# A change to a kernel

A Trainium2 kernel in raw Bass. Each change is traced through the code before it is run; then its result is given, and at the end why.

## The inputs

From the reference program:

~~~python
D_MODEL = 1024
BATCH = 1
SEQ = 256
DEPTH = 4
GRID_W = 64
CTX_LEN = 256
N_MIXERS = 3
N_A = (DEPTH + 2) // 3
N_B = (DEPTH + 1) // 3
N_C = DEPTH // 3
D_FF = 2816
FFN_CONV = 3
A_HEADS = 16
A_KV_HEADS = 4
A_HEAD_DIM = 64
A_WINDOW = 128
A_BLOCK = 128
ROPE_BASE = 10000.0
B_HEADS = 8
B_HEAD_DIM = 128
B_CONV = 3
B_CHUNK = 64
C_HEADS = 4
C_KEY_DIM = 128
C_VAL_DIM = 256
C_GATE_RANK = 16
C_GATE_TAU = 16.0
C_CHUNK = 64
NORM_EPS = 1e-5
DN_ALPHA = (2 * DEPTH) ** 0.25
DN_BETA = (8 * DEPTH) ** -0.25
kernel_name = 'hybrid_interleaved_swa_gdn_gla_prefix_dit'
~~~

The reference program's inputs, by name, type and shape:

~~~text
x: float32 [1, 256, 1024]
c: float32 [1, 1024]
ctx: float32 [1, 256, 1024]
c_ctx: float32 [1024]
ada_w: float32 [4, 1024, 6144]
ada_b: float32 [4, 6144]
ln_g: float32 [4, 2, 1024]
ln_b: float32 [4, 2, 1024]
ffn_w_up: float32 [4, 1024, 5632]
ffn_conv_w: float32 [4, 3, 2816]
ffn_conv_b: float32 [4, 2816]
ffn_w_down: float32 [4, 2816, 1024]
attn_w_qkv: float32 [2, 1024, 1536]
attn_sink: float32 [2, 16]
attn_w_o: float32 [2, 1024, 1024]
gdn_w_in: float32 [1, 1024, 4128]
gdn_conv_w: float32 [1, 3, 3072]
gdn_a_log: float32 [1, 2, 8]
gdn_dt_bias: float32 [1, 2, 8]
gdn_norm_w: float32 [1, 128]
gdn_w_o: float32 [1, 1024, 1024]
gla_w_in: float32 [1, 1024, 3104]
gla_w_gate2: float32 [1, 2, 16, 512]
gla_gate_b: float32 [1, 2, 512]
gla_norm_w: float32 [1, 256]
gla_w_o: float32 [1, 1024, 1024]
~~~

## The kernel

This version passes the check below. Parts that the changes do not touch are left out, as marked.

~~~python
from contextlib import ExitStack, contextmanager
import numpy as np
import concourse.bass as bass
from concourse import mybir
ALU = mybir.AluOpType
ACT = mybir.ActivationFunctionType
AX = mybir.AxisListType
F32 = mybir.dt.float32
F32R = mybir.dt.float32r
U8 = mybir.dt.uint8
P = 128
D = 1024
KT = D // P
CTX = 256
SEQ = 256
TOK = CTX + SEQ
TT = TOK // P
DEPTH = 4
LAYERS = 4
D_FF = 2816
FT = D_FF // P
EPS = 1e-5
ALPHA = (2 * DEPTH) ** 0.25
MOD = 6 * KT
UNIT = KT * 256
PIECE = UNIT // 4
ADA_N = 512
ADA_BLOCKS = 6 * D // ADA_N
ADA_UNITS = 2 * ADA_BLOCKS
ADA_FIRST = 2 * (2 * D // ADA_N)
ADA_SLOTS = 6
NEG = -1e30
A_HEADS, A_KV, A_HD = 16, 4, 64
A_Q = A_HEADS * A_HD
A_SCALE = A_HD ** -0.5
GRID_W = 64
B_HEADS, B_HD = 8, 128
B_TAIL = 4 * B_HEADS
C_HEADS, C_KD, C_VD, C_RANK, C_TAU = 4, 128, 256, 16, 16.0
C_TAIL = 2 * C_RANK
C_K = C_HEADS * C_KD
LEVELS = (1, 2, 4, 8, 16, 32, 64)
NL = len(LEVELS)
ADAB = lambda l, j: (l // 2) * P + (l % 2) * MOD + j
LNG = lambda l, w, t: 2 * P + (l * 2 + w) * KT + t
LNB = lambda l, w, t: 2 * P + 64 + (l * 2 + w) * KT + t
CONVW = lambda l, tap: 3 * P + (l * 3 + tap) * FT
CONVB = lambda l: 3 * P + DEPTH * 3 * FT + l * FT
CVEC = 3 * P + DEPTH * 4 * FT
GDNCW = lambda tap: 6 * P + tap * 24
GDNNW = 6 * P + 72
GLANW = 6 * P + 73
ROWT = 7
ROWS = (96, 96, 128, 128, 128, 112, 75)
STAT = ((4, 5), (0, 1))
K_ID, K_ONE, K_MEAN, K_TRI, K_TRIB, K_STR, K_STRB, K_ROT, K_AM = [P * i for i in range(9)]
K_COS = K_AM + 2 * P
K_SIN = K_COS + SEQ
K_COL = K_SIN + SEQ
K_SEL = K_COL + 4
K_N = K_SEL + 2
# ... lines 62 to 98 left out
    def __init__(self, eng, own, gate):
        self.eng, self.own, self.gate = eng, own, gate
        self.at, self.turn = {}, None
    def skip(self, sem, n=1):
        k = sem.name
        self.at[k] = self.at.get(k, 0) + n
    def next(self, sem, n=1):
        self.skip(sem, n)
        v = self.at[sem.name]
        return v if self.turn is None else v + self.turn[0] * self.turn[1][sem.name]
    def step(self):
        self.skip(self.own)
        return 1
    def count(self):
        return self.next(self.own, 0)
    def stand(self):
        if self.turn is not None:
            self.eng.sem_inc(self.gate, 1)
    @contextmanager
    def loop(self, n, per):
        per = {s.name: k for s, k in per.items()}
        before = dict(self.at)
        with self.eng.Fori(0, n) as i:
            self.turn = (i, per)
            yield i
            self.turn = None
        moved = {k: v - before.get(k, 0) for k, v in self.at.items() if v != before.get(k, 0)}
        assert moved == per, (self.own.name, moved, per)
        for k, v in per.items():
            self.at[k] += (n - 1) * v
def build(nc, a, out):
    with ExitStack() as ctx:
        top = [nc.sbuf_base + (-nc.sbuf_base) % 64]
        def sb(name, shape, dt=F32, at=None):
            size = int(np.prod(shape[1:])) * (1 if dt == U8 else 4)
            if at is None:
                at = top[0]
                top[0] += (size + 63) // 64 * 64
            assert at + size <= nc.sbuf_usable_end, (name, at + size)
            return nc.alloc_sbuf_tensor_at(name, shape, dt, offset=at)
        sem = lambda n: ctx.enter_context(nc.semaphore(n))
        banks = ctx.enter_context(nc.psum_tensor("bank", [P, 8, 512], F32))
        bank = [banks[:, i, :] for i in range(8)]
# ... lines 142 to 215 left out
        cF = sb("cF", [P, 2, TOK], at=LN0 + 2 * K4)
        cb = sb("cb", [P, 2, TOK], at=LN0 + 4 * K4)
# ... lines 218 to 222 left out
        cel = sb("cel", [P, C_HEADS, TT], at=LN0 + 6 * K4 + 1536)
# ... lines 224 to 313 left out
        cb_ready = sem("cumulated_copied")
        dx_ready = sem("exponents_ready")
        f_ready = sem("factors_ready")
        qf_ready = sem("factored_queries_ready")
        kf_ready = sem("factored_keys_ready")
        lv_ready = sem("level_product_ready")
        lv_used = sem("level_product_read")
        el_ready = sem("tile_decay_ready")
# ... lines 322 to 324 left out
        own = {e: sem(f"{e}_step") for e in ("sp", "act", "pe", "dve", "pool")}
# ... lines 326 to 342 left out
        KIND = ["attn", "gdn", "gla", "attn"]
# ... lines 344 to 357 left out
        def _(eng):
            sp = Engine(eng, own["sp"], gates["sp"])
            unit = [0]
            def load(src, ks=KT, shared=False):
                s = unit[0] % 2
                if unit[0] >= 2:
                    eng.wait_ge(w_split, sp.next(w_split, 3 if shared else 4))
                    sp.stand()
                    if shared:
                        eng.wait_ge(w_fourth, sp.next(w_fourth))
                        sp.stand()
                dst = w_raw[:, s, :].rearrange("p (k n) -> p k n", k=ks)
                eng.dma_start(dst, src).then_inc(w_loaded[s], 16)
                unit[0] += 1
            def load_ada(n):
                if n >= ADA_FIRST + 2:
                    eng.wait_ge(ada_done, sp.next(ada_done))
                src = ada_half(0, n % 2, slice(n // 2 * ADA_N, (n // 2 + 1) * ADA_N))
                eng.dma_start(k4(ada_w[:, n % 2, :]), src).then_inc(ada_loaded[n % 2], 16)
# ... lines 377 to 399 left out
            for l in range(LAYERS):
# ... lines 401 to 441 left out
                S = last(l)
# ... lines 443 to 463 left out
        def _(eng):
# ... lines 465 to 482 left out
            def new_x(l, w):
                for t in range(KT):
                    eng.wait_ge(uhi_ready, pool.next(uhi_ready))
                    T = toks(l)
                    eng.tensor_scalar(x[:, t, T], x[:, t, T], vec[:, LNG(l, w, t):LNG(l, w, t) + 1],
                                      vec[:, LNB(l, w, t):LNB(l, w, t) + 1], ALU.mult, ALU.add).then_inc(x_ready, 1)
            def delta_net():
                masks = [(K_TRI, K_STR), (K_TRIB, K_STRB)]
                wide = lambda k: con[:, k:k + P].unsqueeze(1).to_broadcast([P, 4, P])
                eng.wait_ge(sm_a, pool.next(sm_a, 6))
                for s in range(TT):
                    for hg in range(2):
                        if (s, hg) != (0, 0):
                            eng.wait_ge(s_done, pool.next(s_done, 2))
                        for d in range(2):
                            Dm, NLm = bt[d][0], bt[d][3]
                            eng.wait_ge(dt_ready, pool.next(dt_ready))
                            eng.tensor_tensor(NLm[:], Dm[:], wide(masks[d][1]), ALU.mult).then_inc(pds_ready, 1)
                        for d in range(2):
                            Dm, AT = bt[d][0], bt[d][2]
                            eng.tensor_tensor(AT[:], Dm[:], wide(masks[d][0]), ALU.mult).then_inc(pat_ready, 1)
                        for d in range(2):
                            tl = s if d == 0 else s ^ 1
                            E = bt[d][1]
                            eng.wait_ge(e_ready, pool.next(e_ready))
                            eng.tensor_tensor(E[:], E[:], bq[:, hg * 4:hg * 4 + 4, tl * P:(tl + 1) * P], ALU.mult).then_inc(qd_ready, 1)
                eng.wait_ge(s_done, pool.next(s_done, 2))
            def linear_attention():
                for d in range(2):
                    for n in range(C_HEADS * (NL + 2)):
# ... lines 513 to 522 left out
                        F = cF[:, n % 2, :]
# ... lines 524 to 557 left out
        def _(eng):
            act = Engine(eng, own["act"], gates["act"])
            def make_u(l_aff, w, l):
                S = toks(l)
                for t in range(KT):
# ... lines 563 to 571 left out
                    eng.wait_ge(act.own, act.count())
                    eng.activation(u_hi[:, t, S], u32[:, t % 2, S], ACT.Copy).then_inc(uhi_ready, 1)
            first_u = [0]
            def attention(l):
                slot, T = l // 3, toks(l)
                qts = range(T.start // P, TT)
                for n in range(5):
                    eng.wait_ge(w_done, act.next(w_done, 4))
                    for m in range(2):
                        b = bank[(n % 2) * 2 + m]
                        dst, S = (aq[:, 2 * n + m, T], T) if n < 4 else (ak[:, m, :], slice(0, TOK))
                        eng.activation(dst, b[:, S], ACT.Copy).then_inc(q_copied, 1)
                act.skip(w_done, 4)
                eng.wait_ge(rope_done, act.next(rope_done, 10))
# ... lines 586 to 593 left out
                for i in range(len(pairs) + 4):
                    if i < len(pairs):
                        NK = keys(pairs[i][1]) * P
                        es = ast[:, 2, i % 4, :]
                        eng.wait_ge(nm_ready, act.next(nm_ready))
                        eng.activation(es, es, ACT.Exp).then_inc(act.own, act.step())
                        for m in range(2):
                            ins = eng.activation(ap_[:, i % 3, m, 0:NK], bank[2 * (i % 2) + m][:, 0:NK], ACT.Exp, scale=A_SCALE,
                                                 bias=ast[:, 1, i % 4, m:m + 1], accum_out=ast[:, 3, i % 4, m:m + 1])
                        ins.then_inc(exp_done, 1)
                    if 0 <= i - 2 < len(pairs):
                        j = i - 2
                        NK = keys(pairs[j][1]) * P
                        if j >= 3:
                            eng.wait_ge(pv_done, pv0 + (j - 3) // 2 + 1)
                        eng.wait_ge(pt_ready, act.next(pt_ready))
                        eng.activation(apt[:, j % 3, :, 0:NK], banks[:, 4:6, 0:NK], ACT.Copy).then_inc(pts_ready, 1)
                    if i >= 5 and i % 2 == 1:
                        e = (i - 5) // 2
                        t, q = pairs[2 * e]
                        eng.wait_ge(pv_done, pv0 + e + 1)
                        eng.activation(u_hi[:, t, q * P:(q + 2) * P], bank[6][:, 0:256], ACT.Copy).then_inc(oh_ready, 1)
                act.skip(pv_done, len(pairs) // 2)
            def tail_hi():
                eng.wait_ge(tail_loaded, act.next(tail_loaded, 16))
                eng.activation(tw_hi[:], tw[:], ACT.Copy).then_inc(tail_h, 1)
            def delta_net():
                tail_hi()
                for n in range(13):
                    if n < 12:
# ... lines 624 to 626 left out
                        for m in range(2):
                            j = 2 * n + m
                            eng.activation(bc[:, m, :], bank[(n % 2) * 2 + m][:], ACT.Identity,
                                           scale=vec[:, GDNCW(1) + j:GDNCW(1) + j + 1]).then_inc(conv_c, 1)
                        for m in range(2):
                            j = 2 * n + m
# ... lines 633 to 643 left out
                    if n < 8:
                        eng.wait_ge(act.own, act.count())
                        for m in range(2):
                            j = 2 * n + m
# ... lines 648 to 652 left out
                eng.wait_ge(sm_a, act.next(sm_a))
                eng.activation(b_e[:], b_ax[:], ACT.Exp, scale=-1.0).then_inc(act.own, act.step())
                eng.activation(gdp[:, 0, :], gdp[:, 0, :], ACT.Exp).then_inc(act.own, act.step())
                eng.wait_ge(act.own, act.count())
                eng.activation(b_ln[:], b_e[:], ACT.Ln, bias=1.0).then_inc(act.own, act.step())
                eng.activation(b_beta[:], b_beta[:], ACT.Sigmoid).then_inc(sm_b, 1)
                eng.wait_ge(sm_a, act.next(sm_a, 2))
                eng.activation(b_negc[:], b_ngc[:], ACT.Exp, scale=-1.0).then_inc(act.own, act.step())
                eng.activation(b_kd[:], b_kd[:], ACT.Exp).then_inc(act.own, act.step())
                eng.activation(b_egl[:], bank[5][:, 64:128].rearrange("p (t h) -> p t h", t=TT), ACT.Exp).then_inc(sm_b, 1)
                def identities(d):
                    eye = ident.unsqueeze(1).to_broadcast([P, 4, P])
                    eng.activation(bt[d][4][:], eye, ACT.Copy).then_inc(act.own, act.step())
                    eng.activation(bt[d][5][:], eye, ACT.Copy).then_inc(eye_ready, 1)
                eng.wait_ge(sm_a, 6)
                for d in range(2):
                    identities(d)
                for s in range(TT):
                    for hg in range(2):
                        for d in range(2):
                            Dm, E, AT, NLm, Tm, TTm, Am = bt[d]
                            A_, B_, C_ = (bank[3 * d + k] for k in range(3))
                            if (s, hg) != (0, 0):
                                eng.wait_ge(s_done, act.next(s_done))
                            eng.wait_ge(d0_ready, act.next(d0_ready))
                            eng.activation(E[:].rearrange("p a b -> p (a b)"), A_[:], ACT.Exp).then_inc(e_ready, 1)
                            eng.wait_ge(dm_ready, act.next(dm_ready))
                            eng.activation(Dm[:], Dm[:], ACT.Exp).then_inc(dt_ready, 1)
                        for lv in range(1, NL):
                            for d in range(2):
                                eng.wait_ge(a_ready, act.next(a_ready))
                                eng.activation(bt[d][6][:].rearrange("p a b -> p (a b)"), bank[3 * d][:], ACT.Copy).then_inc(am_ready, 1)
                        for d in range(2):
                            if (s, hg) != (TT - 1, 1):
# ... lines 687 to 689 left out
            def linear_attention():
                eng.wait_ge(tail_loaded, act.next(tail_loaded, 16))
                eng.activation(tw_hi[:], ctw[:], ACT.Copy).then_inc(tail_h, 1)
                for n in range(8):
                    eng.wait_ge(w_done, act.next(w_done, 4))
# ... lines 695 to 704 left out
                for i in range(8):
                    r = clg[:, i % 3, :]
                    if i >= 3:
                        eng.wait_ge(la_ready, act.next(la_ready))
                    eng.wait_ge(lg_ready, act.next(lg_ready))
                    eng.activation(r, bank[i % 4][:], ACT.Abs).then_inc(act.own, act.step())
                    eng.wait_ge(act.own, act.count())
                    eng.activation(r, r, ACT.Exp, scale=-1.0).then_inc(act.own, act.step())
                    eng.wait_ge(act.own, act.count())
                    eng.activation(r, r, ACT.Ln, bias=1.0).then_inc(l1_ready, 1)
                eng.wait_ge(la_ready, act.next(la_ready, 3))
                for d in range(2):
                    for n in range(C_HEADS * (NL + 2)):
                        h, v = divmod(n, NL + 2)
                        B, F = cb[:, h % 2, :], cF[:, n % 2, :]
                        if v == 0:
                            eng.wait_ge(cum_ready, act.next(cum_ready))
                            if (d, h) > (0, 1):
                                eng.wait_ge(act.own, act.count())
                            eng.activation(B, bank[2 + h % 2][:], ACT.Copy, scale=1.0 / C_TAU).then_inc(cb_ready, 1)
                            eng.wait_ge(cb_ready, act.next(cb_ready))
                            end = B.rearrange("p (t n) -> p t n", t=TT)[:, :, (P - 1) * (1 - d)]
                            if h == 0 and d == 1:
                                eng.wait_ge(s_done, act.next(s_done, 2 * TT))
                                eng.wait_ge(st_upd, act.next(st_upd, 2 * TT))
                            eng.activation(cel[:, h, :], end, ACT.Exp).then_inc(el_ready, 1)
                        eng.wait_ge(dx_ready, act.next(dx_ready))
                        eng.activation(F, B if v == 0 else F, ACT.Exp).then_inc(f_ready, 1)
                        if v == 0:
                            eng.wait_ge(f_ready, act.next(f_ready))
                        else:
                            act.skip(f_ready)
                eng.wait_ge(s_done, act.next(s_done, 2 * TT))
                eng.wait_ge(st_upd, act.next(st_upd, 2 * TT))
            def head_finish(o, gate, heads, dim):
                for i in range(len(heads) + 2):
                    if 0 <= i - 1 < len(heads):
                        j = i - 1
                        if j >= 2:
                            eng.wait_ge(og_ready, act.next(og_ready))
                        eng.wait_ge(ss_ready, act.next(ss_ready))
                        eng.activation(sq[:, j % 2, :], bank[4 + j % 2][:], ACT.Sqrt, bias=con[:, K_COL + 2:K_COL + 3],
                                       scale=1.0 / dim).then_inc(rt_ready, 1)
                    if i < len(heads):
                        for m, t in enumerate(heads[i]):
                            eng.activation(sq[:, 2 + m, :], o[:, t, :], ACT.Square).then_inc(sq_ready, 1)
                    if i - 2 >= 0:
                        for t in heads[i - 2]:
                            eng.wait_ge(og2_ready, act.next(og2_ready))
                            eng.activation(u_hi[:, t, :], o[:, t, :], ACT.Copy).then_inc(oh_ready, 1)
                eng.wait_ge(og_ready, act.next(og_ready, 2))
            def load_ada(l, slot, c):
                eng.dma_start(k4(ada_w[:, slot, :]), ada_half(l, slot, bass.ds(c, ADA_N))).then_inc(ada_loaded[slot], 16)
            def norm_stats(l, w):
                S = toks(l)
                for t in range(KT):
                    eng.wait_ge(c_ready, act.next(c_ready))
                    if t >= 4:
                        eng.wait_ge(sq_used, act.next(sq_used))
                    eng.activation(sq[:, t % 4, S], x[:, t, S], ACT.Square).then_inc(sq_ready, 1)
                act.skip(sq_used, 3)
                eng.wait_ge(act.own, act.count())
                eng.activation(warm[:], con[:, K_COL:K_COL + 1], ACT.Sqrt).then_inc(act.own, act.step())
                eng.wait_ge(var_ready, act.next(var_ready))
                eng.activation(rstd[:, S], bank[STAT[w][1]][:, S], ACT.Sqrt, bias=con[:, K_COL:K_COL + 1]).then_inc(std_ready, 1)
# ... lines 770 to 775 left out
            for l in range(LAYERS):
                T = toks(l)
# ... lines 778 to 801 left out
                def up_pair(i, load):
# ... lines 803 to 806 left out
                    for m in range(2):
                        f = i * 2 + m
                        eng.activation(cv[:, m, T], bank[m][:, T], ACT.Identity,
                                       bias=vec[:, bass.ds(f + CONVB(l), 1)],
                                       scale=vec[:, bass.ds(f + CONVW(l, 1), 1)]).then_inc(conv_c, 1)
                    if load:
                        eng.wait_ge(ada_done, act.next(ada_done))
# ... lines 814 to 832 left out
                def g_hi(slot, gf, wait):
                    if wait:
                        eng.wait_ge(w_done, act.next(w_done, 2))
                        act.stand()
                    eng.activation(gs_hi[:, slot, T], gf, ACT.Copy).then_inc(gs_h, 1)
                eng.wait_ge(g_done, act.next(g_done, 2))
                act.skip(g_done, -2)
# ... lines 840 to 852 left out
        def _(eng):
            pe = Engine(eng, own["pe"], gates["pe"])
            ada_n = [0]
            def piece(q, shared):
                if shared and q == 3:
                    eng.wait_ge(w_fourth, pe.next(w_fourth))
                else:
                    eng.wait_ge(w_split, pe.next(w_split))
                pe.stand()
            def column_unit(hi, lo, banks, T, first=None, shared=False):
                for q in range(4):
                    piece(q, shared)
                    for k in (2 * q, 2 * q + 1):
                        if first:
                            first(k)
                        for m in range(2):
                            c = (k % 2) * 256 + m * P
                            for n, (w, v) in enumerate(((w_hi, lo), (w_lo, hi), (w_hi, hi))):
                                mm = eng.matmul(bank[banks[m]][:, T], w[:, q, c:c + P], v[:, k, T],
                                                start=(k == 0 and n == 0), stop=(k == KT - 1 and n == 2))
                    mm.then_inc(w_done, 1)
            def token_unit(banks):
                for q in range(4):
                    eng.wait_ge(w_split, pe.next(w_split))
                    for k in (2 * q, 2 * q + 1):
                        for t in range(TT):
                            c = (k % 2) * 256
                            for n, (w, v) in enumerate(((w_hi, u_lo), (w_lo, u_hi), (w_hi, u_hi))):
                                mm = eng.matmul(bank[banks[t]][:, 0:256], v[:, k, t * P:(t + 1) * P], w[:, q, c:c + 256],
                                                start=(k == 0 and n == 0), stop=(k == KT - 1 and n == 2))
                    mm.then_inc(w_done, 1)
            def attention(l):
                slot, T = l // 3, toks(l)
                qts = range(T.start // P, TT)
                def rotate(t, src):
                    if t >= 2:
                        eng.wait_ge(rot_used, pe.next(rot_used))
                    eng.matmul(bank[4 + t % 2][:, 0:SEQ], con[:, K_ROT:K_ROT + P], src, start=True, stop=True).then_inc(rot_ready, 1)
# ... lines 891 to 905 left out
                for i in range(len(pairs) + 4):
                    if i < len(pairs):
                        t, qt = pairs[i]
                        NK = keys(qt) * P
# ... lines 910 to 956 left out
            def tail_unit():
                eng.wait_ge(tail_ready, pe.next(tail_ready))
                for t in range(TT):
                    for k in range(KT):
                        for n, (w, v) in enumerate(((tw_hi, u_lo), (tw_lo, u_hi), (tw_hi, u_hi))):
                            mm = eng.matmul(bank[6][:, t * 32:(t + 1) * 32], v[:, k, t * P:(t + 1) * P], w[:, k, :],
                                            start=(k == 0 and n == 0), stop=(k == KT - 1 and n == 2))
                mm.then_inc(tail_done, 1)
            def head_finish(heads):
                for i, tiles in enumerate(heads):
                    if i >= 2:
                        eng.wait_ge(rt_ready, pe.next(rt_ready))
                    for m, t in enumerate(tiles):
                        eng.wait_ge(sq_ready, pe.next(sq_ready))
                        mm = eng.matmul(bank[4 + i % 2][:], ones, sq[:, 2 + m, :], start=(m == 0), stop=(m == len(tiles) - 1))
                    mm.then_inc(ss_ready, 1)
                eng.wait_ge(rt_ready, pe.next(rt_ready, 2))
            def linear_attention():
# ... lines 975 to 990 left out
                token_unit((4, 5, 6, 7))
                eng.wait_ge(v_ready, pe.next(v_ready, 8))
                eng.wait_ge(w2_loaded, pe.next(w2_loaded, 48))
                for i in range(8):
                    t, z = divmod(i, 2)
                    if i >= 4:
                        eng.wait_ge(la_ready, pe.next(la_ready))
                    eng.matmul(bank[i % 4][:], clow[:, t * P:(t + 1) * P], cw2[:, z * C_K:(z + 1) * C_K],
                               start=True, stop=True).then_inc(lg_ready, 1)
                eng.wait_ge(la_ready, pe.next(la_ready, 4))
                def cumulate(d, h):
                    k = (K_TRI, K_TRIB)[d]
                    if (d, h) > (0, 1):
                        eng.wait_ge(cb_ready, pe.next(cb_ready))
                    for t in range(TT):
                        mm = eng.matmul(bank[2 + h % 2][:, t * P:(t + 1) * P], cla[:, t, d * C_K + h * C_KD:d * C_K + (h + 1) * C_KD],
                                        con[:, k:k + P], start=True, stop=True)
                    mm.then_inc(cum_ready, 1)
                cumulate(0, 0)
                for d in range(2):
                    for n in range(C_HEADS * (NL + 2)):
                        h, v = divmod(n, NL + 2)
                        if v == 0 and (d, h) != (1, C_HEADS - 1):
                            cumulate(*((d, h + 1) if h + 1 < C_HEADS else (1, 0)))
                        if (d, n) >= (0, 2):
                            eng.wait_ge(lv_used, pe.next(lv_used))
                        eng.wait_ge(qf_ready, pe.next(qf_ready))
                        if v >= 2:
                            eng.wait_ge(kf_ready, pe.next(kf_ready))
                        for t in range(TT):
                            tk = slice(t * P, (t + 1) * P)
# ... lines 1022 to 1040 left out
                                o = bank[4 + hp][:, j * P:(j + 1) * P]
                                eng.matmul(o, cS[:, h, z * P:(z + 1) * P], cqe[:, h, tk], start=True, stop=False)
                                mm = eng.matmul(o, cvt[:, tl, h * C_VD + z * P:h * C_VD + (z + 1) * P], cAT[:, h, tk], start=False, stop=True)
                            mm.then_inc(od_ready, 1)
                            for j in range(2):
                                h = 2 * hp + j
                                mm = eng.matmul(bank[6 + hp][:, j * C_VD:(j + 1) * C_VD], ckl[:, h, tl, :], cvt[:, tl, h * C_VD:(h + 1) * C_VD],
                                                start=True, stop=True)
                            mm.then_inc(s_done, 1)
                eng.wait_ge(st_upd, pe.next(st_upd, 2))
                eng.wait_ge(bo_ready, pe.next(bo_ready, 2))
                eng.wait_ge(lv_used, pe.next(lv_used, 2))
                eng.wait_ge(cb_ready, pe.next(cb_ready, 2))
            def delta_net():
                for n in range(16 + 2):
                    if n < 16:
                        if 2 <= n < 14:
                            eng.wait_ge(conv_done, pe.next(conv_done, 2))
                        elif n >= 14:
                            eng.wait_ge(gate_done, pe.next(gate_done, 2))
                        column_unit(u_hi, u_lo, (0, 1) if n % 2 == 0 else (2, 3), slice(0, TOK), first=u_tile if n == 0 else None)
                    if 1 <= n <= 8:
                        for m in range(2):
                            if n >= 2:
                                eng.wait_ge(rt_ready, pe.next(rt_ready))
# ... lines 1066 to 1169 left out
            def ada_unit(h, ring, slot, loaded):
                eng.wait_ge(loaded, pe.next(loaded, 16))
                pe.stand()
                for j in range(4):
                    mm = eng.matmul(bank[7][32 * j:32 * j + 32, :], sT[:, 4 * h + j, :], ring[:, slot, j * ADA_N:(j + 1) * ADA_N],
                                    start=(h == 0), stop=(h == 1))
                mm.then_inc(ada_done, 1)
            def ada_turn(n, b=6):
                eng.wait_ge(ada_copied, pe.next(ada_copied))
                pe.stand()
                for m in range(4):
                    j = n * 4 + m
                    dst = bank[b][:, j * 2:j * 2 + 2] if isinstance(n, int) else bank[b][:, bass.ds(j * 2, 2)]
                    mm = eng.matmul(dst, arow[:, m * P:(m + 1) * P], con[:, K_SEL:K_SEL + 2], start=True, stop=True)
                mm.then_inc(ada_turned, 1)
            def mean_sum(l, w, t):
                eng.wait_ge(r_ready, pe.next(r_ready))
                S = toks(l)
                mm = eng.matmul(bank[STAT[w][0]][:, S], meanw, x[:, t, S], start=(t == 0), stop=(t == KT - 1))
                if t == KT - 1:
                    mm.then_inc(mean_ready, 1)
            def variance_sums(l, w):
                S = toks(l)
                var = bank[STAT[w][1]][:, S]
                for t in range(KT):
                    eng.wait_ge(sq_ready, pe.next(sq_ready))
                    mm = eng.matmul(var, meanw, sq[:, t % 4, S], start=(t == 0), stop=(t == KT - 1))
                    mm.then_inc(var_ready if t == KT - 1 else sq_used, 1)
            def u_tile(k):
                if k not in seen:
                    seen.add(k)
                    eng.wait_ge(u_ready, pe.next(u_ready))
            seen = set()
            eng.wait_ge(s_con, pe.next(s_con, 16 * 18))
            for t in range(ROWT):
                R = ROWS[t]
# ... lines 1206 to 1220 left out
            for l in range(LAYERS):
                T = toks(l)
# ... lines 1223 to 1248 left out
                def up_pair(i, first=None):
                    column_unit(u_hi, u_lo, (0, 1), T, first=first, shared=last(l) and first is None)
                    if more:
                        ada_turn(i)
                        ada_unit(0, ada_w, 0, ada_loaded[0])
                    eng.wait_ge(g_done, pe.next(g_done, 2))
                    pe.stand()
                    column_unit(u_hi, u_lo, (2, 3), T, shared=last(l))
                    if more:
                        ada_unit(1, ada_w, 1, ada_loaded[1])
                    eng.wait_ge(conv_done, pe.next(conv_done, 2))
                    pe.stand()
# ... lines 1261 to 1300 left out
        def _(eng):
            dve = Engine(eng, own["dve"], gates["dve"])
            def mod_add(l, j0, j1, src):
                b = vec[:, ADAB(l, j0):ADAB(l, j1)].unsqueeze(2).to_broadcast([P, j1 - j0, 2])
                return eng.tensor_tensor(mod[:, l, j0:j1], src.rearrange("p (j s) -> p j s", s=2), b, ALU.add)
            def modulation(l, parts=range(6), add=True):
                if add:
                    J = slice(parts[0] * KT, (parts[-1] + 1) * KT)
# ... lines 1309 to 1331 left out
            def u_low(l, t):
                S = toks(l)
                eng.wait_ge(uhi_ready, dve.next(uhi_ready))
                eng.tensor_tensor(u_lo[:, t, S], u32[:, t % 2, S], u_hi[:, t, S].bitcast(F32), ALU.subtract).then_inc(u_ready, 1)
            def residual(l, w, t, b):
                for s in seqs(l):
                    ins = eng.scalar_tensor_tensor(x[:, t, half(s)], bank[b][:, half(s)], gat[:, l, w, t, s:s + 1],
                                                   x[:, t, half(s)], ALU.mult, ALU.add)
                    if s == 1:
                        ins.then_inc(r_ready, 1)
            def ada_copy(first=False):
                eng.wait_ge(ada_done, dve.next(ada_done, 2))
                dve.stand()
                if not first:
                    eng.wait_ge(ada_turned, dve.next(ada_turned))
                    dve.stand()
                eng.tensor_copy(arow[:], bank[7][:]).then_inc(ada_copied, 1)
            def attention(l):
# ... lines 1350 to 1365 left out
                for i in range(len(pairs) + 5):
                    if i >= 6 and i % 2 == 0:
                        e = (i - 6) // 2
                        t, q = pairs[2 * e]
                        S = slice(q * P, (q + 2) * P)
# ... lines 1371 to 1382 left out
                    if 0 <= i - 1 < len(pairs):
                        j = i - 1
                        es, total, rec = (ast[:, k, j % 4, :] for k in (2, 3, 4))
                        NK = keys(pairs[j][1]) * P
# ... lines 1387 to 1405 left out
            def tail_low():
                eng.wait_ge(tail_h, dve.next(tail_h))
                eng.tensor_tensor(tw_lo[:], tw[:], tw_hi[:].bitcast(F32), ALU.subtract).then_inc(tail_ready, 1)
            def conv(cb, b, w0, w2, S):
                v3 = lambda t, lo, hi: t.rearrange("p (s n) -> p s n", s=2)[:, S[0]:S[-1] + 1, lo:hi]
                eng.scalar_tensor_tensor(v3(cb, 1, 256), v3(b, 0, 255), w0, v3(cb, 1, 256), ALU.mult, ALU.add).then_inc(dve.own, dve.step())
                eng.wait_ge(dve.own, dve.count())
                eng.scalar_tensor_tensor(v3(cb, 0, 255), v3(b, 1, 256), w2, v3(cb, 0, 255), ALU.mult, ALU.add).then_inc(conv_done, 1)
            def delta_net():
# ... lines 1415 to 1442 left out
                eng.memset(bS[:], 0.0).then_inc(dve.own, dve.step())
                eng.wait_ge(dve.own, dve.count())
                eng.scalar_tensor_tensor(b_ax[:], b_x[:], -1.0, b_x[:], ALU.mult, ALU.max).then_inc(sm_a, 1)
                eng.wait_ge(sm_b, dve.next(sm_b))
                eng.scalar_tensor_tensor(b_g[:], b_x[:], 0.0, b_ln[:], ALU.max, ALU.add).then_inc(dve.own, dve.step())
                eng.wait_ge(dve.own, dve.count())
                ea = gdp[:, 0, :].unsqueeze(1).to_broadcast([P, TT, H2])
                eng.tensor_tensor(b_g[:], b_g[:], ea, ALU.mult).then_inc(dve.own, dve.step())
                eng.wait_ge(dve.own, dve.count())
                eng.tensor_scalar(b_g[:], b_g[:], -1.0, None, ALU.mult).then_inc(sm_a, 1)
                eng.tensor_scalar(b_nbeta[:], b_beta[:], -1.0, None, ALU.mult).then_inc(dve.own, dve.step())
                eng.wait_ge(gc_ready, dve.next(gc_ready))
                v4 = lambda t: t.rearrange("p (t h) -> p t h", t=TT)
                eng.tensor_scalar(b_ngc[:], v4(bank[5][:, 0:64]), -1.0, None, ALU.mult).then_inc(dve.own, dve.step())
                eng.wait_ge(dve.own, dve.count())
                eng.tensor_tensor(b_kd[:], v4(bank[5][:, 64:128]), b_ngc[:], ALU.add).then_inc(sm_a, 1)
                eng.wait_ge(sm_b, dve.next(sm_b))
                eng.tensor_scalar(b_negc[:], b_negc[:], -1.0, None, ALU.mult).then_inc(sm_a, 3)
                dve.skip(sm_a, 6)
                for s in range(TT):
                    for hg in range(2):
# ... lines 1464 to 1493 left out
                        for d in range(2):
                            AT = bt[d][2]
# ... lines 1496 to 1547 left out
            def linear_attention():
                eng.memset(cw2[:], 0.0).then_inc(dve.own, dve.step())
                eng.memset(clow[32:33, :], 1.0).then_inc(w2_zero, 1)
                eng.wait_ge(tail_h, dve.next(tail_h))
                eng.tensor_tensor(tw_lo[:], ctw[:], tw_hi[:].bitcast(F32), ALU.subtract).then_inc(tail_ready, 1)
                eng.wait_ge(tail_done, dve.next(tail_done))
                eng.tensor_copy(clt[:], bank[6][:, 0:TT * C_TAIL]).then_inc(low_copied, 1)
# ... lines 1555 to 1561 left out
                        eng.tensor_copy(clow[0:C_TAIL, :], bank[7][0:C_TAIL, :]).then_inc(low_ready, 1)
                for i in range(8):
                    t, z = divmod(i, 2)
                    eng.wait_ge(l1_ready, dve.next(l1_ready))
                    eng.scalar_tensor_tensor(cla[:, t, z * C_K:(z + 1) * C_K], bank[i % 4][:], 0.0, clg[:, i % 3, :],
                                             ALU.min, ALU.subtract).then_inc(la_ready, 1)
                stages = C_HEADS * (NL + 2)
                for d in range(2):
                    eng.memset(cS[:], 0.0).then_inc(dve.own, dve.step())
                    for n in range(stages + 2):
                        if n < stages:
                            h, v = divmod(n, NL + 2)
                            B, F = cb[:, h % 2, :], cF[:, n % 2, :]
                            if (d, n) >= (0, 2):
                                eng.wait_ge(qf_ready, dve.next(qf_ready))
                                if (n - 2) % (NL + 2) >= 2:
                                    eng.wait_ge(kf_ready, dve.next(kf_ready))
                            if v == 0:
                                eng.wait_ge(cb_ready, dve.next(cb_ready))
                                eng.sem_inc(dx_ready, 1)
                            elif v == 1:
                                q = lambda t: t.rearrange("p (t n) -> p t n", t=TT)
                                c = (P - 1) * (1 - d)
                                eng.tensor_tensor(q(F), q(B)[:, :, c:c + 1].to_broadcast([P, TT, P]), q(B), ALU.subtract).then_inc(dx_ready, 1)
                            else:
                                b = LEVELS[NL + 1 - v]
                                part = lambda t, z: t.rearrange("p (n z b) -> p n z b", z=2, b=b)[:, :, z, :]
                                ref = part(B, 0)[:, :, b - 1:b] if d == 0 else part(B, 1)[:, :, 0:1]
                                ref = ref.to_broadcast([P, TOK // (2 * b), b])
                                eng.tensor_tensor(part(F, 1 - d), part(B, 1 - d), ref, ALU.subtract).then_inc(dve.own, dve.step())
                                eng.tensor_tensor(part(F, d), ref, part(B, d), ALU.subtract).then_inc(dx_ready, 1)
                        if n >= 2:
                            h, v = divmod(n - 2, NL + 2)
                            src = bank[n % 2][:].rearrange("p (t n) -> p t n", t=TT)
                            dst = cAT[:, h, :].rearrange("p (t n) -> p t n", t=TT)
                            eng.wait_ge(lv_ready, dve.next(lv_ready))
                            if v == 0:
                                ins = eng.tensor_tensor(dst, src, ident.unsqueeze(1).to_broadcast([P, TT, P]), ALU.mult)
                            elif v == 1:
                                ins = eng.tensor_copy(ckl[:, h], src)
                            else:
                                lv = NL + 1 - v
                                eng.wait_ge(lv_used, dve.next(lv_used, 0))
                                m = msk[:, (NL if d else 0) + lv, :].unsqueeze(1).to_broadcast([P, TT, P])
                                ins = eng.copy_predicated(dst, m, src)
                            ins.then_inc(lv_used, 1)
                            dve.skip(lv_used)
                    eng.wait_ge(el_ready, dve.next(el_ready, C_HEADS))
                    for s in range(TT):
                        tl = s if d == 0 else s ^ 1
                        for hp in range(2):
                            dst = co[:, 4 * hp:4 * hp + 4, tl * P:(tl + 1) * P]
                            src = bank[4 + hp][:].rearrange("p (a b) -> p a b", a=4)
                            eng.wait_ge(od_ready, dve.next(od_ready))
                            if d == 0:
                                eng.tensor_copy(dst, src).then_inc(bo_ready, 1)
                            else:
                                eng.tensor_tensor(dst, dst, src, ALU.add).then_inc(bo_ready, 1)
                            eng.wait_ge(s_done, dve.next(s_done))
                            for j in range(2):
# ... lines 1622 to 1626 left out
                    eng.wait_ge(st_upd, dve.next(st_upd, 0))
                eng.wait_ge(qf_ready, dve.next(qf_ready, 2))
                eng.wait_ge(kf_ready, dve.next(kf_ready, 2))
                eng.wait_ge(bo_ready, dve.next(bo_ready, 16))
            def head_finish(o, gate, heads, nw):
                for i in range(len(heads) + 1):
                    if i < len(heads):
                        r = sq[:, i % 2, :]
                        eng.wait_ge(rt_ready, dve.next(rt_ready))
                        eng.reciprocal(r, r).then_inc(dve.own, dve.step())
                        eng.wait_ge(dve.own, dve.count())
                        for m, t in enumerate(heads[i]):
                            ins = eng.scalar_tensor_tensor(o[:, t, :], o[:, t, :], vec[:, nw + m:nw + m + 1], r, ALU.mult, ALU.mult)
                            if m == len(heads[i]) - 1:
                                ins.then_inc(og_ready, 1)
                        eng.wait_ge(og_ready, dve.next(og_ready))
                        for m, t in enumerate(heads[i]):
                            eng.tensor_tensor(o[:, t, :], o[:, t, :], gate[:, t, :], ALU.mult).then_inc(og2_ready, 1)
                    if i >= 1:
                        for t in heads[i - 1]:
                            eng.wait_ge(oh_ready, dve.next(oh_ready))
                            eng.tensor_tensor(u_lo[:, t, :], o[:, t, :], u_hi[:, t, :].bitcast(F32), ALU.subtract).then_inc(o_ready, 1)
            def fourth(s):
                eng.wait_ge(w_done, dve.next(w_done, 4))
                dve.stand()
                eng.wait_ge(w_loaded[s], dve.next(w_loaded[s], 16))
                dve.stand()
                src = w_raw[:, s, 3 * PIECE:]
                eng.tensor_scalar(w_hi[:, 3, :], src, 1.0, 0.0, ALU.mult, ALU.add).then_inc(dve.own, dve.step())
                eng.wait_ge(dve.own, dve.count())
                dve.stand()
                eng.tensor_tensor(w_lo[:, 3, :], src, w_hi[:, 3, :].bitcast(F32), ALU.subtract).then_inc(w_fourth, 1)
            def norm(l, w, final=False):
                S = toks(l)
                mean = bank[STAT[w][0]][:, S]
                eng.wait_ge(mean_ready, dve.next(mean_ready))
                for t in range(KT):
                    eng.tensor_tensor(x[:, t, S], x[:, t, S], mean, ALU.subtract).then_inc(c_ready, 1)
                eng.wait_ge(std_ready, dve.next(std_ready))
                eng.reciprocal(rstd[:, S], rstd[:, S]).then_inc(dve.own, dve.step())
                eng.wait_ge(dve.own, dve.count())
                for t in range(KT + 1):
                    if t < KT:
# ... lines 1670 to 1696 left out
            for l in range(LAYERS):
                T = toks(l)
# ... lines 1699 to 1718 left out
                U = unit_of_up
# ... lines 1720 to 1726 left out
                with dve.loop(FT // 2, per) as i:
                    if not more:
                        fourth((U + 1) % 2)
                    for m in range(2):
# ... lines 1731 to 1734 left out
                        S = seqs(l)
                        v3 = lambda t, lo, hi: t.rearrange("p (s n) -> p s n", s=2)[:, S[0]:S[-1] + 1, lo:hi]
                        eng.scalar_tensor_tensor(v3(cv[:, m, :], 1, 256), v3(bank[m][:], 0, 255), w0,
                                                          v3(cv[:, m, :], 1, 256), ALU.mult, ALU.add).then_inc(dve.own, dve.step())
                        eng.wait_ge(dve.own, dve.count())
                        dve.stand()
                        eng.scalar_tensor_tensor(v3(cv[:, m, :], 0, 255), v3(bank[m][:], 1, 256), w2,
# ... lines 1742 to 1760 left out
                def g_lo(slot, gf):
                    eng.wait_ge(gs_h, dve.next(gs_h))
                    dve.stand()
                    eng.tensor_tensor(gs_lo[:, slot, T], gf, gs_hi[:, slot, T].bitcast(F32), ALU.subtract).then_inc(gs_ready, 1)
# ... lines 1765 to 1785 left out
            S = slice(CTX, TOK)
# ... lines 1787 to 1795 left out
INPUTS = ("x", "c", "ctx", "c_ctx", "ada_w", "ada_b", "ln_g", "ln_b", "ffn_w_up", "ffn_conv_w", "ffn_conv_b",
          "ffn_w_down", "attn_w_qkv", "attn_sink", "attn_w_o", "gdn_w_in", "gdn_conv_w", "gdn_a_log", "gdn_dt_bias",
          "gdn_norm_w", "gdn_w_o", "gla_w_in", "gla_w_gate2", "gla_gate_b", "gla_norm_w", "gla_w_o")
def kernel(**inputs):
# ... lines 1800 to 1804 left out
    for name in INPUTS + ("consts", "masks"):
        v = np.ascontiguousarray({"consts": consts, "masks": masks}.get(name) if name in ("consts", "masks") else inputs[name])
        arrays[f"in_{name}"] = v
        aps[name] = nc.dram_tensor(f"in_{name}", v.shape, mybir.dt.from_np(v.dtype), kind="ExternalInput").ap()
    out = nc.dram_tensor("out_x", (1, SEQ, D), F32, kind="ExternalOutput").ap()
# ... lines 1810 to 1813 left out
~~~

## The check

Each version is built for the chip and then run in the instruction-level simulator with its race detector on. The run must end, and the outputs must be finite and agree with the reference within bounds. A version can fail by a data race, a semaphore race, a deadlock, NaN or inf, wrong values, a read of memory that it has not written, or a refusal by the build. The simulator fills memory that was never written with NaN and refuses most reads of bytes that still belong to an earlier tile.

## Change 1, to the kernel above

~~~diff
--- before.py
+++ after.py
@@ -716,24 +716,27 @@
                 for d in range(2):
                     for n in range(C_HEADS * (NL + 2)):
                         h, v = divmod(n, NL + 2)
-                        B, F = cb[:, h % 2, :], cF[:, n % 2, :]
+                        B, F = bank[2 + h % 2][:], cF[:, n % 2, :]
+                        if v > 0:
+                            eng.wait_ge(dx_ready, act.next(dx_ready))
                         if v == 0:
+                            if (d, h) > (0, 0):
+                                eng.wait_ge(qf_ready, d * C_HEADS * (NL + 2) + n - 1)
+                                eng.wait_ge(kf_ready, d * C_HEADS * NL + h * NL - 1)
                             eng.wait_ge(cum_ready, act.next(cum_ready))
-                            if (d, h) > (0, 1):
-                                eng.wait_ge(act.own, act.count())
-                            eng.activation(B, bank[2 + h % 2][:], ACT.Copy, scale=1.0 / C_TAU).then_inc(cb_ready, 1)
-                            eng.wait_ge(cb_ready, act.next(cb_ready))
+                            eng.activation(cb[:, h % 2, :], B, ACT.Copy).then_inc(cb_ready, 1)
+                            eng.activation(F, B, ACT.Exp, scale=1.0 / C_TAU).then_inc(f_ready, 1)
                             end = B.rearrange("p (t n) -> p t n", t=TT)[:, :, (P - 1) * (1 - d)]
                             if h == 0 and d == 1:
                                 eng.wait_ge(s_done, act.next(s_done, 2 * TT))
                                 eng.wait_ge(st_upd, act.next(st_upd, 2 * TT))
-                            eng.activation(cel[:, h, :], end, ACT.Exp).then_inc(el_ready, 1)
-                        eng.wait_ge(dx_ready, act.next(dx_ready))
-                        eng.activation(F, B if v == 0 else F, ACT.Exp).then_inc(f_ready, 1)
-                        if v == 0:
-                            eng.wait_ge(f_ready, act.next(f_ready))
+                            eng.activation(cel[:, h, :], end, ACT.Exp, scale=1.0 / C_TAU).then_inc(el_ready, 1)
+                        elif v == 1:
+                            eng.activation(F, F, ACT.Exp, scale=1.0 / C_TAU).then_inc(f_ready, 1)
                         else:
-                            act.skip(f_ready)
+                            part = lambda z: F.rearrange("p (n z b) -> p n z b", z=2, b=LEVELS[NL + 1 - v])[:, :, z, :]
+                            eng.activation(part(1 - d), part(1 - d), ACT.Exp, scale=1.0 / C_TAU)
+                            eng.activation(part(d), part(d), ACT.Exp, scale=-1.0 / C_TAU).then_inc(f_ready, 1)
                 eng.wait_ge(s_done, act.next(s_done, 2 * TT))
                 eng.wait_ge(st_upd, act.next(st_upd, 2 * TT))
             def head_finish(o, gate, heads, dim):
@@ -1000,8 +1003,6 @@
                 eng.wait_ge(la_ready, pe.next(la_ready, 4))
                 def cumulate(d, h):
                     k = (K_TRI, K_TRIB)[d]
-                    if (d, h) > (0, 1):
-                        eng.wait_ge(cb_ready, pe.next(cb_ready))
                     for t in range(TT):
                         mm = eng.matmul(bank[2 + h % 2][:, t * P:(t + 1) * P], cla[:, t, d * C_K + h * C_KD:d * C_K + (h + 1) * C_KD],
                                         con[:, k:k + P], start=True, stop=True)
@@ -1050,7 +1051,6 @@
                 eng.wait_ge(st_upd, pe.next(st_upd, 2))
                 eng.wait_ge(bo_ready, pe.next(bo_ready, 2))
                 eng.wait_ge(lv_used, pe.next(lv_used, 2))
-                eng.wait_ge(cb_ready, pe.next(cb_ready, 2))
             def delta_net():
                 for n in range(16 + 2):
                     if n < 16:
@@ -1571,25 +1571,24 @@
                     for n in range(stages + 2):
                         if n < stages:
                             h, v = divmod(n, NL + 2)
-                            B, F = cb[:, h % 2, :], cF[:, n % 2, :]
+                            B, F = bank[2 + h % 2][:], cF[:, n % 2, :]
+                            R = cb[:, h % 2, :]
                             if (d, n) >= (0, 2):
                                 eng.wait_ge(qf_ready, dve.next(qf_ready))
                                 if (n - 2) % (NL + 2) >= 2:
                                     eng.wait_ge(kf_ready, dve.next(kf_ready))
-                            if v == 0:
+                            if v == 1:
                                 eng.wait_ge(cb_ready, dve.next(cb_ready))
-                                eng.sem_inc(dx_ready, 1)
-                            elif v == 1:
+                                eng.wait_ge(el_ready, dve.next(el_ready))
                                 q = lambda t: t.rearrange("p (t n) -> p t n", t=TT)
                                 c = (P - 1) * (1 - d)
-                                eng.tensor_tensor(q(F), q(B)[:, :, c:c + 1].to_broadcast([P, TT, P]), q(B), ALU.subtract).then_inc(dx_ready, 1)
-                            else:
+                                eng.tensor_tensor(q(F), q(R)[:, :, c:c + 1].to_broadcast([P, TT, P]), q(B), ALU.subtract).then_inc(dx_ready, 1)
+                            elif v >= 2:
                                 b = LEVELS[NL + 1 - v]
-                                part = lambda t, z: t.rearrange("p (n z b) -> p n z b", z=2, b=b)[:, :, z, :]
-                                ref = part(B, 0)[:, :, b - 1:b] if d == 0 else part(B, 1)[:, :, 0:1]
-                                ref = ref.to_broadcast([P, TOK // (2 * b), b])
-                                eng.tensor_tensor(part(F, 1 - d), part(B, 1 - d), ref, ALU.subtract).then_inc(dve.own, dve.step())
-                                eng.tensor_tensor(part(F, d), ref, part(B, d), ALU.subtract).then_inc(dx_ready, 1)
+                                pair = lambda t: t.rearrange("p (n m) -> p n m", m=2 * b)
+                                r = b - 1 + d
+                                eng.tensor_tensor(pair(F), pair(B), pair(R)[:, :, r:r + 1].to_broadcast([P, TOK // (2 * b), 2 * b]),
+                                                  ALU.subtract).then_inc(dx_ready, 1)
                         if n >= 2:
                             h, v = divmod(n - 2, NL + 2)
                             src = bank[n % 2][:].rearrange("p (t n) -> p t n", t=TT)
@@ -1606,7 +1605,6 @@
                                 ins = eng.copy_predicated(dst, m, src)
                             ins.then_inc(lv_used, 1)
                             dve.skip(lv_used)
-                    eng.wait_ge(el_ready, dve.next(el_ready, C_HEADS))
                     for s in range(TT):
                         tl = s if d == 0 else s ^ 1
                         for hp in range(2):
~~~

### Trace

1. The diff, hunk by hunk.
 - ACT: B becomes `bank[2 + h % 2]`. At v=0 there are raw waits on `qf_ready` and `kf_ready`, an unscaled copy into `cb`, then an Exp straight to F, then `cel`. `dx_ready` is waited only for v>0. The v>=2 Exp is split in two with opposite scale signs.
 - PE `cumulate`: the `cb_ready` wait is gone, as is the closing `cb_ready` wait.
 - DVE stages: B is the bank, R is `cb`. Nothing is done at v=0. v=1 waits on `cb_ready` and `el_ready`. v>=2 is one subtract over pairs.
 - DVE scan: the wait for four `el_ready` is gone.

2. Counts. NL=7, so there are 9 stages a head, 36 per direction.
 - `dx_ready`: DVE increments once for each v>0, 32 per direction. ACT waits once for each v>0, also 32. These agree.
 - `cb_ready`: ACT gives 8 in all; DVE takes one at each v=1, 8 in all.
 - `el_ready`: 8 given, and 8 taken at v=1. By the d=0 scan DVE has taken 4, which is what the removed wait demanded.
 - `f_ready`: still one per stage. The removed `dve.step()` goes with its own removed `then_inc`, so `dve.count()` stays consistent.

3. Do the raw values protect the F slot? At head h, v=0, n=9h, F is slot n%2, last used at stage n-2 (v=7 of head h-1).
 - Through stage n-2 there are n-1 `qf_ready` increments. For d=0, h=1, n=9 the wait is 8, covering stages 0..7. For d=1, h=0 it is 36+0-1=35, covering through stage 34 of d=0.
 - `kf_ready` exists only for v>=2. At h=1 the wait is 7-1=6, covering v=2..7. At d=1, h=0 it is 28-1=27, stage 34 again. At d=1, h=3 it is 28+21-1=48.
 - `KIND` has a single "gla", so absolute values start from zero unless an unseen block uses these names. ACT, PE and DVE print no increments of either, so they come from Pool's omitted lines.

4. Can ACT's first F write (d=0, n=0) hit an older user of those bytes now that the DVE `dx_ready` handshake is gone? `cF` sits in a reused region. Before the stages ACT has waited for all 8 `la_ready` (five in the loop, three after), which follow DVE's earlier work, and `cum_ready` follows PE's. The old handshake was a bare DVE `sem_inc` and ordered no Pool work beyond this. DVE first writes slot 1 after `cb_ready`. Nothing is lost here.

5. PSUM bank lifetime. DVE now reads bank 2+h%2 through v=8 of head h, while `cumulate` lost its wait.
 - Head 0 reads bank 2 through n=8. PE writes bank 2 for head 2 at n=9. Before that, PE at n=8 executed `eng.wait_ge(qf_ready, pe.next(qf_ready))` and the `kf_ready` wait. Those factors need F of stage 8, which ACT released after `dx_ready` of stage 8, DVE's last read of head 0.
 - Middle: at d=0, n=27, `cumulate(1, 0)` writes bank 2, last read by head 2 at stage 26. PE has waited for stage 26.
 - Turn: at d=1, n=0, `cumulate(1, 1)` writes bank 3, last read by head 3 at stage 35, also waited for. The chain assumes Pool raises `qf_ready` after reading F, as the code needs anyway.
 - `cumulate(0, 1)` writes bank 3 after `pe.next(la_ready, 4)` completed the eight.

6. ACT and DVE in one bank at once would raise a PSUM collision, two reads included, as the Trainium skill's PSUM page states. ACT reads bank 2+h%2 three times: the copy, the Exp and `end`. The last increments `el_ready`, and DVE's first bank read at v=1 is behind `eng.wait_ge(el_ready, dve.next(el_ready))`. ACT's queue is strict FIFO, so the first two reads are also past. When ACT moves to head h+1, it uses the other bank, so DVE may still be busy in the old one. No overlap.

7. `cb` reuse. ACT overwrites `cb[:, h % 2, :]` at head h; DVE read it as R for head h-2. ACT passed `dx_ready` of stage 8 of head h-1 first, and DVE issued that after all of head h-2. Closed.

8. Values. Old v>=2: half 1-d held B-ref and half d held ref-B, with B already divided by 16. New: both halves hold B-ref unscaled; half 1-d gets scale 1/16 and half d gets -1/16. For ref, `r = b - 1 + d`: d=0 gives b-1, the end of the first half; d=1 gives b, the start of the second. With v=2, b=64, pairs of 128; with v=8, b=1, pairs of 2, index 0 or 1. v=1 uses column 127 or 0 of each tile. Both `cel` and v=0 apply 1/16. All agree with the old expressions.

9. Legality. The DVE subtract has one PSUM input and one SBUF input, which is allowed. ACT may read PSUM. The two half-size Exps cover disjoint halves of F, and only the second increments `f_ready`; ACT FIFO order makes that second completion cover the first. ACT no longer reads `cb`, since it reads the bank, so the removed own waits had no read of `cb` left to guard. R is written by the copy before `cb_ready`.

10. Circular wait at the turn? ACT at d=1, h=0 waits for `s_done` and `st_upd` of the d=0 scan. DVE reaches that scan before its d=1 `el_ready` wait, and PE's scan precedes its d=1 stages. The first scan needs only d=0 results. No cycle. At d=1, n=0 the DVE test `(n - 2) % (NL + 2)` is 7, then 8 at n=1, so both take `kf_ready`, as before.

11. A moved release: in the old order ACT waited for `s_done` and `st_upd` before the v=0 Exp that raises `f_ready` at d=1. Now that `f_ready` comes first. Which data could be touched early? Only stage d=1, n=0; n=1 needs `el_ready`, then `dx_ready`, then ACT past both waits. Pool's v=0 product presumably fills `cqe` for head 0, which PE still reads in the d=0 scan: `eng.matmul(o, cS[:, h, z * P:(z + 1) * P], cqe[:, h, tk], ...)`. If Pool relied on `f_ready` alone, its write would race. Pool's `linear_attention` waits are in left-out lines 513-522 and 524-557, so whether Pool has its own scan wait cannot be read. The printed lines neither close nor prove this.

12. `cel` itself: written at d=1 after `st_upd`, so DVE's scan reads of the old `cel` are past. `cAT` and `ckl` are written by DVE after its own scan, whose last `s_done` waits follow PE's reads. After the stages, PE's reuse of banks 2 and 3 is covered by the stage 35 factor waits, so the dropped closing `cb_ready` wait leaves no gap.

13. Weighing. Counts, bank lifetimes, arithmetic and operand rules all hold. The riskiest newly exposed access that the print can settle is PE's `cumulate` over a bank DVE was reading, closed by `eng.wait_ge(qf_ready, pe.next(qf_ready))` of the previous stage. The remaining risk is the early `f_ready` at the direction change, which would be a data race on `cqe` if Pool lacks its own wait. With no printed fault, the forecast is a pass, with that reservation.

Verdict before the run: it passes the check (chance of passing: 66 in 100).

### Result

The version passed the check. It also gave the right result on a Trainium2 chip.

## Why change 1 passed

A near version failed with a semaphore race:

~~~text
SemaphoreRace: DVE (I-18017) increments semaphore 198:exponents_ready from 9 to 10 and is not ordered after Activation (I-4073)'s wait for it >= 9, which can be met by DVE (I-18011) (incremented it to 9) and also by this update: on hardware the wait may pass after either.
~~~

From that version to this one:

~~~diff
--- before.py
+++ after.py
@@ -718,6 +718,10 @@
                         h, v = divmod(n, NL + 2)
                         B, F = bank[2 + h % 2][:], cF[:, n % 2, :]
-                        eng.wait_ge(dx_ready, act.next(dx_ready))
+                        if v > 0:
+                            eng.wait_ge(dx_ready, act.next(dx_ready))
                         if v == 0:
+                            if (d, h) > (0, 0):
+                                eng.wait_ge(qf_ready, d * C_HEADS * (NL + 2) + n - 1)
+                                eng.wait_ge(kf_ready, d * C_HEADS * NL + h * NL - 1)
                             eng.wait_ge(cum_ready, act.next(cum_ready))
                             eng.activation(cb[:, h % 2, :], B, ACT.Copy).then_inc(cb_ready, 1)
@@ -1574,7 +1578,5 @@
                                 if (n - 2) % (NL + 2) >= 2:
                                     eng.wait_ge(kf_ready, dve.next(kf_ready))
-                            if v == 0:
-                                eng.sem_inc(dx_ready, 1)
-                            elif v == 1:
+                            if v == 1:
                                 eng.wait_ge(cb_ready, dve.next(cb_ready))
                                 eng.wait_ge(el_ready, dve.next(el_ready))
@@ -1582,5 +1584,5 @@
                                 c = (P - 1) * (1 - d)
                                 eng.tensor_tensor(q(F), q(R)[:, :, c:c + 1].to_broadcast([P, TT, P]), q(B), ALU.subtract).then_inc(dx_ready, 1)
-                            else:
+                            elif v >= 2:
                                 b = LEVELS[NL + 1 - v]
                                 pair = lambda t: t.rearrange("p (n m) -> p n m", m=2 * b)
~~~

The easiest break was the `dx_ready` handshake. In the near version ACT waited on it in every stage, and DVE answered v=0 with a bare `eng.sem_inc(dx_ready, 1)`. That version increments once a stage, counted from stage 0, so increment 9 is stage 8, the subtract of I-18011. Increment 10 is the bare one of stage 9 (I-18017). After `cb_ready` moved to v=1, DVE at stage 9 had waited only for the factors of stage 7, so nothing placed it after ACT's wait for 9.

The message states the fault: the wait for 9 could be met by I-18011 and also by the later update, which nothing ordered after the wait. Ordinary stages also increment before ACT's previous wait is known to have passed, but there the increment rides on a DVE engine instruction behind the earlier subtract; the bare one does not. The PSUM page adds why this is real: a sequencer increment can fire while earlier engine work is in flight.

In the original kernel the bare increment stood behind `eng.wait_ge(cb_ready, dve.next(cb_ready))`, and ACT's copy for that head follows its stage 8 wait.

This version drops both ends: `if v > 0:` guards ACT's wait, and DVE begins at `if v == 1:`, behind `cb_ready`. The slot guard that the handshake carried is restored by `eng.wait_ge(qf_ready, d * C_HEADS * (NL + 2) + n - 1)` and the `kf_ready` wait. At stage 9 these ask for 8 and 6, which cover stage 7, the last user of that `cF` slot.

The trace in hindsight. The forecast was right. Step 3 decided most: 8 and 6 at stage 9, 35 and 27 at the turn, and 48 for the last head all recount correctly. Steps 5 and 6 close the bank risks.

The gap is in steps 2 and 4: they match 32 increments to 32 waits and weigh the handshake only as memory protection. They do not ask whether a bare increment could satisfy an earlier wait, the fault of the near version.

Step 3 took the Pool increments, and step 5 Pool's order of reading, from left-out lines. Step 11 guessed at Pool's `cqe` write. The pass shows no race there in the simulated program; which unseen Pool line orders it stays unprinted.

To carry over. When a change moves the wait that stood before a bare `sem_inc`, check that the increment is still ordered after the consumer's previous wait on that semaphore, or after the increments which that wait counted, beyond matching totals. If the handshake is removed, check that its buffer-reuse guard reappears on the new writer with the right counts.
